# A change to a kernel

A Trainium2 kernel in raw Bass. Each change is traced through the code before it is run; then its result is given, and at the end why.

## The inputs

From the reference program:

~~~python
D_MODEL = 1024
BATCH = 1
SEQ = 256
DEPTH = 1
D_RNN = 1024
RNN_BLOCKS = 8
RNN_BLOCK_W = D_RNN // RNN_BLOCKS
CONV_W = 4
LRU_C = 8.0
N_HEADS = 8
HEAD_DIM = 128
D_ATTN = N_HEADS * HEAD_DIM
ROT_DIM = HEAD_DIM // 4
ROPE_THETA = 500000.0
DILATED_GROUPS = ((128, 1), (512, 4), (2048, 16))
NEG_INF = -1e30
IN_WIDTHS = (D_RNN, D_RNN, D_ATTN, D_ATTN, D_ATTN, D_ATTN, D_MODEL, D_MODEL)
D_IN = sum(IN_WIDTHS)
IN_SPLITS = [int(s) for s in np.cumsum(IN_WIDTHS)[:-1]]
NORM_EPS = 1e-6
DEPTH_2 = 2
PLE_DIM = 256
D_FF = 2816
EPS = 1e-6
ROPE_THETA_2 = 10000.0
RET_THETA = 10000.0
N_NORMS = 7
A_HEADS = 4
A_DK = 128
A_DV = 128
A_CHUNK = 64
B_Q_HEADS = 8
B_KV_HEADS = 2
B_HEAD_DIM = 64
B_WINDOW = 128
B_BLOCK = 128
C_HEADS = 4
C_DK = 256
C_DV = 512
C_CHUNK = 128
N_EVEN = (DEPTH_2 + 1) // 2
N_ODD = DEPTH_2 // 2
A_KW = A_HEADS * A_DK
A_VW = A_HEADS * A_DV
B_QW = B_Q_HEADS * B_HEAD_DIM
B_KW = B_KV_HEADS * B_HEAD_DIM
EVEN_IN = 2 * A_KW + 2 * A_VW + B_QW + 2 * B_KW
def setup_inputs(seed=0):
    out = dict(first_inputs(seed))
    for name, value in second_inputs(seed + 1).items():
        if name != "x":
            out[name + "_2"] = value
    return out
def setup_inputs(seed=0):
    import zlib
    import numpy as np
    out = dict(_drawn_inputs(seed))
    spreads = {}
    factors = {'g_norm': 8.0,
     'b_mod': 4.484,
     'b_gate': 27.388,
     'conv_b': 7.419,
     'b_a': 63.762,
     'b_x': 50.495,
     'hgrn_lb_2': 6.031}
    for name, (base, spread) in spreads.items():
        noise = np.random.default_rng([zlib.crc32(name.encode()), seed]).standard_normal(out[name].shape)
        drawn = base * np.exp(spread * noise) if base else spread * noise
        out[name] = __import__('jax').numpy.asarray(drawn.astype(out[name].dtype))
    for name, factor in factors.items():
        out[name] = (out[name] * factor).astype(out[name].dtype)
    return out
~~~

## The kernel

This version passes the check below. Parts that the changes do not touch are left out, as marked.

~~~python
import math
from contextlib import ExitStack
import numpy as np
import concourse.bass as bass
from concourse import mybir
from concourse.alu_op_type import AluOpType as ALU
F32 = mybir.dt.float32
F32R = mybir.dt.float32r
I32 = mybir.dt.int32
ACT = mybir.ActivationFunctionType
AX_X = mybir.AxisListType.X
P = 128
SEQ, D = 256, 1024
TOK = SEQ // P
KC = D // P
UNIT = 2048
RING = 4
BANK = 512
# ... lines 19 to 22 left out
CONV_W = 4
# ... lines 24 to 29 left out
A_HEADS, A_CHUNK = 4, 64
B_HEADS, B_HD, B_KV = 8, 64, 2
C_HEADS, C_DK, C_DV = 4, 256, 512
FREQ1, FREQB, FREQC = ROT1 // 2, B_HD // 2, C_DK // 2
FREQS = FREQ1 + FREQB + FREQC
ROPE1 = slice(0, FREQ1)
ROPEB = slice(FREQ1, FREQ1 + FREQB)
ROPEC = slice(FREQ1 + FREQB, FREQS)
# ... lines 38 to 45 left out
def raw_of(u):
    return u + N_MOD1 + (N_MOD2 if u >= U_GATE else 0)
G_Q, G_K, G_XZ0, G_V, G_ZA, G_XZ1, G_GR, G_GA, G_OA, G_OR, G_WO = range(11)
SLOTS = 8 * 11
HEAD_SLOT = 38
GATE_R, GATE_I = (33, 57), (35, 59)
# ... lines 52 to 57 stand in the diff
    COL[_name] = _at
    _at += _n
N_COLS = _at
def build(nc, io):
    with ExitStack() as ctx:
        def sem(name):
            return ctx.enter_context(nc.semaphore(name))
# ... lines 65 to 76 left out
        xn = sb("xn", [P, TOK, D])
        feed_hi = sb("feed_hi", [P, KC, SEQ], F32R)
        feed_lo = sb("feed_lo", [P, KC, SEQ], F32R)
# ... lines 80 to 99 left out
        pre_rs = sb("pre_rs", [P, TOK])
# ... lines 101 to 103 left out
        ssm = sb("ssm", [P, 4, 4])
        msm = sb("msm", [P, 4, 4])
        rsm = sb("rsm", [P, 4, 4])
# ... lines 107 to 192 left out
        qcT = sb("qcT", [P, KC, SEQ])
        kcT = sb("kcT", [P, KC, SEQ])
        feed2_hi = placed("feed2_hi", [P, KC, SEQ], F32R, pool_at)
        feed2_lo = placed("feed2_lo", [P, KC, SEQ], F32R, pool_at + 4 * KC * SEQ)
        vc = sb("vc", [P, TOK, C_HEADS, C_DV])
        sgc = sb("sgc", [P, TOK, C_HEADS, C_DV])
        att_c = sb("att_c", [P, C_HEADS, 3 * P])
        ropec_a = sb("ropec_a", [P, C_HEADS, 2, FREQC])
        ropec_b = sb("ropec_b", [P, C_HEADS, 2, FREQC])
        acc = [ctx.enter_context(nc.psum_tensor(f"acc{t}", [P, 2 * BANK], F32)) for t in range(TOK)]
        turn = ctx.enter_context(nc.psum_tensor("turn", [P, 2, BANK], F32))
        aux = ctx.enter_context(nc.psum_tensor("aux", [P, 2, BANK], F32))
# ... lines 205 to 208 left out
        even_loaded, odd_loaded = sem("even_loaded"), sem("odd_loaded")
# ... lines 210 to 220 left out
        mix_ready = sem("mix_ready")
        acc_free = [sem(f"acc_free{t}") for t in range(TOK)]
        turned = [sem(f"turned{i}") for i in range(2)]
        moved = [sem(f"moved{i}") for i in range(2)]
        fed_hi = sem("fed_hi")
        staged_act, staged_dve = sem("staged_act"), sem("staged_dve")
# ... lines 227 to 239 left out
        rnn_fed, rnn_fed_hi = sem("rnn_fed"), sem("rnn_fed_hi")
        max_ready = sem("max_ready")
        scores_ready, scores_read = sem("scores_ready"), sem("scores_read")
        probs_ready, probs_turned, probs_moved = sem("probs_ready"), sem("probs_turned"), sem("probs_moved")
        mixed, mixed_read = sem("mixed"), sem("mixed_read")
        gate_zeroed, gate_bias = sem("gate_zeroed"), sem("gate_bias")
# ... lines 246 to 251 stand in the diff
        sb_ready, swa_p, sink_in, sink_exp = sem("sb_ready"), sem("swa_p"), sem("sink_in"), sem("sink_exp")
        sq_ready, sqm_ready, rstdm_ready, silu_ready, gated = (
            sem("sq_ready"), sem("sqm_ready"), sem("rstdm_ready"), sem("silu_ready"), sem("gated"))
        ple_gate, ple_mul, ple_hi, ple_lo = sem("ple_gate"), sem("ple_mul"), sem("ple_hi"), sem("ple_lo")
        def lanes(t):
            return slice(P * t, P * t + P)
# ... lines 258 to 265 left out
        gates_at = []
        block = ctx.enter_context(nc.Block())
        @block.scalar
        def _(act):
            n = {"u": 0, "e": [0, 0], "first": 0, "used": 0, "tb": 0, "ss": 0, "h": 0, "ple": 0, "mix": 0, "pre": 0}
            def hi(times=1, it=None):
                for _ in range(times):
                    u = n["u"]
                    n["u"] += 1
                    if u >= U_TOTAL:
                        return
                    more = 0 if it is None else it
                    act.wait_ge(loaded[u % RING], more * 16 + 16 * (raw_of(u) // RING + 1))
                    if u >= RING:
                        act.wait_ge(unit_used, more * RING + (u - RING + 1))
                    act.activation(whi[:, u % RING, :], raw[:, u % RING, :], ACT.Copy).then_inc(hi_ready, 1)
            def sums(t, units=RING, it=None):
                n["e"][t] += 1
                if t == 0:
                    n["first"] += 1
                    act.wait_ge(first_sums, n["first"] if it is None else it + n["first"])
                else:
                    n["used"] += units
                    act.wait_ge(unit_used, n["used"] if it is None else it * RING + n["used"])
            def mix():
                n["mix"] += 1
                act.wait_ge(mix_ready, n["mix"])
            def square_sum(src, junk):
                i = n["ss"] % 4
                n["ss"] += 1
                act.activation(junk, src, ACT.Square, accum_out=ss[:, i:i + 1]).then_inc(ss_ready, 1)
            def pre_square(t, junk):
                act.activation(junk, h[:, t, :], ACT.Square, accum_out=pre_ss[:, t:t + 1]).then_inc(pre_sums, 1)
            def pre_scale(t):
                n["pre"] += 1
                act.wait_ge(pre_rstd, n["pre"])
            def next_turn(it=None):
                b, k = n["tb"] % 2, n["tb"] // 2
                n["tb"] += 1
                act.wait_ge(turned[b], (0 if it is None else it) + (k + 1))
                return b
            def feed(dst, t, parts=2):
                for i in range(parts):
                    b = next_turn()
                    act.activation(dst[:, 4 * i:4 * i + 4, lanes(t)],
                                   turn[:, b, :].rearrange("p (c s) -> p c s", c=4), ACT.Copy).then_inc(fed_hi, 1)
# ... lines 312 to 317 left out
            act.activation(c_act[:, :], cols[:, COL["c"]:COL["c"] + KC], ACT.Silu).then_inc(c_ready, 1)
# ... lines 319 to 322 left out
            act.activation(tiny[:, 2, :], tiny[:, 1, :], ACT.Exp, scale=-1.0).then_inc(lam_exp, 1)
# ... lines 324 to 577 left out
            def even():
# ... lines 579 to 581 left out
                for t in range(TOK):
                    pre_scale(t)
                    sums(t)
                    act.activation(xn[:, t, 0:BANK], acc[t][:, 0:BANK], ACT.Identity,
                                   scale=pre_rs[:, t:t + 1]).then_inc(staged_act, 1)
                    act.activation(xn[:, t, BANK:D], acc[t][:, BANK:D], ACT.Silu,
                                   scale=pre_rs[:, t:t + 1]).then_inc(acc_free[t], 1)
# ... lines 589 to 592 left out
                for t in range(TOK):
                    sums(t)
                    act.activation(sga2[:, t, :, :], acc[t][:, BANK:D].rearrange("p (a d) -> p a d", a=A_HEADS),
                                   ACT.Silu, scale=pre_rs[:, t:t + 1]).then_inc(silu_ready, 1)
                    act.activation(va[:, t, :], acc[t][:, 0:BANK], ACT.Identity, scale=pre_rs[:, t:t + 1])\
                        .then_inc(acc_free[t], 1)
                    if t == 0:
                        act.wait_ge(moved[0], n["tb"] // 2)
                        act.wait_ge(moved[1], n["tb"] // 2)
# ... lines 602 to 609 left out
                act.activation(ks[:, :, :], ff[:, :, :], ACT.Exp, scale=-1.0).then_inc(ea_ready, 1)
                act.wait_ge(ebd_in, 1)
                act.activation(ebd[:, :, :], ebd[:, :, :], ACT.Exp).then_inc(ea_ready, 1)
                sums(0)
                act.activation(vb[:, 0, :], acc[0][:, BANK + P:BANK + 2 * P], ACT.Identity,
                               scale=pre_rs[:, 0:1]).then_inc(v_ready, 1)
                act.activation(xn[:, 0, 0:BANK + P], acc[0][:, 0:BANK + P], ACT.Identity,
                               scale=pre_rs[:, 0:1]).then_inc(acc_free[0], 1)
                hi(2)
                hi()
                sums(1, units=3)
                act.activation(vb[:, 1, :], acc[1][:, BANK + P:BANK + 2 * P], ACT.Identity,
                               scale=pre_rs[:, 1:2]).then_inc(v_ready, 1)
                act.activation(xn[:, 1, 0:BANK + P], acc[1][:, 0:BANK + P], ACT.Identity,
                               scale=pre_rs[:, 1:2]).then_inc(acc_free[1], 1)
                for t in range(TOK):
                    n["tb"] += 2
                for i in range(B_HEADS + 1):
                    if i < B_HEADS:
                        act.wait_ge(sb_ready, i + 1)
                        act.activation(s2[:, i % 2, 0:P], s2[:, i % 2, 0:P], ACT.Exp, bias=nm[:, i, 0:1],
                                       accum_out=den[:, i, 0:1])
                        act.activation(s2[:, i % 2, P:], s2[:, i % 2, P:], ACT.Exp, bias=nm[:, i, 1:2],
                                       accum_out=den[:, i, 1:2]).then_inc(swa_p, 1)
                    if i >= 1:
                        b = next_turn()
                        if i >= 3:
                            act.wait_ge(mixed, HEADS + i - 2)
                        act.activation(pt2[:, (i - 1) % 2, :], turn[:, b, 0:3 * P], ACT.Copy).then_inc(moved[b], 1)
                act.wait_ge(sink_in, 1)
                act.activation(esink[:, :, :], esink[:, :, :], ACT.Exp).then_inc(sink_exp, 1)
                for t in range(TOK):
                    n["e"][t] += 1
                    mix()
                    act.activation(xn[:, t, 0:BANK], acc[t][:, 0:BANK], ACT.Square).then_inc(sq_ready, 1)
                for t in range(TOK):
                    feed(feed_hi, t)
                mixer_end(U_EVEN_OUT, [ymix[:, t, :] for t in range(TOK)])
            def odd():
# ... lines 649 to 696 stand in the diff
            ffn(True, 0)
            embedding(0)
            ffn(False, 1)
            odd()
            ffn(True, 1)
            embedding(1)
        @block.sync
        def _(sp):
# ... lines 705 to 709 left out
            for r in range(N_MOD1):
                if r >= RING:
                    wait_mod(sp, r - RING)
                sp.dma_start(raw[:, r % RING, :], io["units"][r]).then_inc(loaded[r % RING], 16)
            for j in range(RING):
                wait_mod(sp, N_MOD1 - RING + j)
                sp.dma_start(raw[:, j, :], io["units"][N_MOD1 + j]).then_inc(loaded[j], 16)
# ... lines 717 to 720 left out
            with sp.Fori(0, U_GATE // RING - 1) as it:
                for j in range(RING):
                    wait_rest(sp, j, it)
                    sp.dma_start(raw[:, j, :], io["units"][bass.ds(it * RING + (N_MOD1 + RING + j), 1)][0])\
                        .then_inc(loaded[j], 16)
            for j in range(N_MOD2):
                wait_rest(sp, U_GATE - RING + j)
                sp.dma_start(raw[:, j, :], io["units"][N_MOD1 + U_GATE + j]).then_inc(loaded[j], 16)
            for j in range(RING):
                wait_mod(sp, N_MOD1 + j)
                sp.dma_start(raw[:, j, :], io["units"][raw_of(U_GATE) + j]).then_inc(loaded[j], 16)
            with sp.Fori(0, U_TOTAL // RING - U_GATE // RING - 1) as it:
                for j in range(RING):
                    wait_rest(sp, U_GATE + j, it)
                    sp.dma_start(raw[:, j, :], io["units"][bass.ds(it * RING + (raw_of(U_GATE) + RING + j), 1)][0])\
                        .then_inc(loaded[j], 16)
            for u in range(U_TOTAL // RING * RING, U_TOTAL):
                wait_rest(sp, u - RING)
                sp.dma_start(raw[:, u % RING, :], io["units"][raw_of(u)]).then_inc(loaded[u % RING], 16)
            stages = 1 + 2 * 4
            for t in range(TOK):
                sp.wait_ge(normed, 2 * (TOK * (stages - 1) + t + 1))
                sp.dma_start(io["out"][lanes(t), :], h[:, t, :]).then_inc(stored, 16)
            sp.wait_ge(stored, 16 * TOK)
        @block.gpsimd
        def _(pool):
            n = {"step": 0, "ss": 0, "ssm": 0, "pre": 0}
            def step(ins):
                n["step"] += 1
                ins.then_inc(pool_step, 1)
# ... lines 751 to 770 left out
            def rstd_heads(i, heads, width):
                n["ssm"] += 1
                pool.wait_ge(sqm_ready, n["ssm"])
# ... lines 774 to 821 left out
        def _(dve):
            n = {"u": 0, "e": [0, 0], "first": 0, "used": 0, "tb": 0, "fed": 0, "rs": 0, "step": 0, "silu": 0,
                 "h": 0, "ple": 0, "post": 0, "pre": 0, "aux": 0, "att": 0}
            def mark(ins):
                n["step"] += 1
                ins.then_inc(dve_step, 1)
            def settle():
                dve.wait_ge(dve_step, n["step"])
            def lo(times=1, it=None):
                for _ in range(times):
                    u = n["u"]
                    n["u"] += 1
                    if u >= U_TOTAL:
                        return
                    dve.wait_ge(hi_ready, u + 1 if it is None else it * RING + (u + 1))
                    dve.tensor_tensor(wlo[:, u % RING, :], raw[:, u % RING, :],
                                      whi[:, u % RING, :].bitcast(F32), ALU.subtract).then_inc(lo_ready, 1)
            def sums(t, units=RING, it=None):
                n["e"][t] += 1
                if t == 0:
                    n["first"] += 1
                    dve.wait_ge(first_sums, n["first"] if it is None else it + n["first"])
                else:
                    n["used"] += units
                    dve.wait_ge(unit_used, n["used"] if it is None else it * RING + n["used"])
            def no_sums(t, units=RING):
                n["e"][t] += 1
                n["first" if t == 0 else "used"] += 1 if t == 0 else units
            def next_turn(it=None):
                b, k = n["tb"] % 2, n["tb"] // 2
                n["tb"] += 1
                dve.wait_ge(turned[b], k + 1 if it is None else it + (k + 1))
                return b
            def take(dst, b=None, columns=4 * P, groups=4):
                b = next_turn()
                src = turn[:, b, 0:columns]
                dve.tensor_copy(dst, src.rearrange("p (c s) -> p c s", c=groups) if groups > 1 else src)\
                    .then_inc(moved[b], 1)
                return b, (n["tb"] - 1) // 2 + 1
            def feed(dst, hi_part, t, parts=2):
                for i in range(parts):
                    b = next_turn()
                    n["fed"] += 1
                    dve.wait_ge(fed_hi, n["fed"])
                    part = (slice(None), slice(4 * i, 4 * i + 4), lanes(t))
                    dve.tensor_tensor(dst[part], turn[:, b, :].rearrange("p (c s) -> p c s", c=4),
                                      hi_part[part].bitcast(F32), ALU.subtract).then_inc(moved[b], 1)
# ... lines 869 to 903 left out
            def rotate(t, heads, half, table, a, b, width):
                x = xn[:, t, 0:heads * width].rearrange("p (a d) -> p a d", a=heads)[:, :, 0:2 * half]\
                    .rearrange("p a (i f) -> p a i f", i=2)
                cos4 = cos_t[:, t, table].rearrange("p (a i f) -> p a i f", a=1, i=1)
                sin3 = sin_t[:, t, table].rearrange("p (a f) -> p a f", a=1)
                mark(dve.tensor_tensor(a[:, :, :, :], x, cos4.to_broadcast([P, heads, 2, half]), ALU.mult))
                mark(dve.scalar_tensor_tensor(b[:, :, 0, :], x[:, :, 1, :], -1.0,
                                              sin3.to_broadcast([P, heads, half]), ALU.mult, ALU.mult))
                mark(dve.tensor_tensor(b[:, :, 1, :], x[:, :, 0, :], sin3.to_broadcast([P, heads, half]), ALU.mult))
                settle()
                dve.tensor_tensor(x, a[:, :, :, :], b[:, :, :, :], ALU.add).then_inc(staged_dve, 1)
# ... lines 915 to 1283 left out
            def even():
# ... lines 1285 to 1303 left out
                for a in range(A_HEADS):
                    ins = dve.tensor_tensor_scan(ff[:, a, :], reset_a[:, :], fT[:, a, :], 0.0, ALU.mult, ALU.add)
# ... lines 1306 to 1338 left out
                dve.wait_ge(acc_free[0], n["e"][0])
# ... lines 1340 to 1344 left out
                dve.wait_ge(acc_free[1], n["e"][1])
                rotate(1, B_HEADS + B_KV, FREQB, ROPEB, ropeb_a, ropeb_b, B_HD)
                for a in range(A_HEADS):
                    n["aux"] += 1
                    dve.wait_ge(aux_ready, n["aux"])
                    dve.copy_predicated(att_a[:, a, :], mask_a[:, :].bitcast(I32), aux[:, a % 2, 0:3 * P])\
                        .then_inc(aux_read, 1)
                take(qbT[:, :, lanes(1)])
                take(kbT[:, lanes(1)], columns=P, groups=1)
                for i in range(B_HEADS):
                    n["aux"] += 1
                    dve.wait_ge(aux_ready, n["aux"])
                    if i >= 2:
                        use = n["tb"] + i - 2
                        dve.wait_ge(turned[use % 2], use // 2 + 1)
                    s = s2[:, i % 2, :]
                    dve.scalar_tensor_tensor(s, aux[:, i % 2, 0:3 * P], B_HD ** -0.5, bias_b[:, :], ALU.mult, ALU.add)\
                        .then_inc(aux_read, 1)
                    dve.wait_ge(aux_read, n["aux"])
# ... lines 1364 to 1368 left out
                n["tb"] += B_HEADS
# ... lines 1370 to 1378 left out
                for t in range(TOK):
                    dve.wait_ge(sq_ready, t + 1)
                    dve.reduce_sum(ssm[:, t, 0:A_HEADS], xn[:, t, 0:BANK].rearrange("p (a d) -> p a d", a=A_HEADS), AX_X)\
                        .then_inc(sqm_ready, 1)
                dve.wait_ge(gated, TOK)
                for t in range(TOK):
# ... lines 1385 to 1389 left out
                    dve.wait_ge(rstdm_ready, t + 1)
                    for a in range(A_HEADS):
                        ins = dve.scalar_tensor_tensor(ymix[:, t, P * a:P * a + P], acc[t][:, P * a:P * a + P],
                                                       rsm[:, t, a:a + 1], sga2[:, t, a, :], ALU.mult, ALU.mult)
                        if a < A_HEADS - 1:
                            mark(ins)
                        if a == A_HEADS - 2:
                            settle()
                    ins.then_inc(acc_free[t], 1)
                for t in range(TOK):
                    feed(feed_lo, feed_hi, t)
                mixer_end(U_EVEN_OUT)
            def odd():
                feed(feed_lo, feed_hi, 1)
                def attend(a):
                    n["aux"] += 1
# ... lines 1406 to 1449 stand in the diff
            ffn(True, 0)
            embedding(0)
            ffn(False, 1)
            odd()
            ffn(True, 1)
            embedding(1)
        @block.tensor
        def _(pe):
            n = {"u": 0, "e": [0, 0], "tb": 0, "h": 0, "dve": 0, "act": 0, "aux": 0, "normed": 0}
            def ready(t, it=None):
                if n["e"][t]:
                    pe.wait_ge(acc_free[t], n["e"][t] if it is None else it + n["e"][t])
                n["e"][t] += 1
            def three(out, xh, xl, wh, wl, first, last):
                pe.matmul(out, xh, wh, start=first, stop=False)
                pe.matmul(out, xh, wl, start=False, stop=False)
                return pe.matmul(out, xl, wh, start=False, stop=last)
            def wide(u, i, t):
                s = u % RING
                for k in range(4):
                    c = 4 * (i % 2) + k
                    w = slice(BANK * k, BANK * k + BANK)
                    last = three(acc[t][:, BANK * (i // 2):BANK * (i // 2) + BANK], feed_hi[:, c, lanes(t)],
                                 feed_lo[:, c, lanes(t)], whi[:, s, w], wlo[:, s, w], c == 0, c == KC - 1)
                return last
            def narrow(u, t):
                s = u % RING
                for c in range(KC):
                    w = slice(256 * c, 256 * c + 256)
                    last = three(acc[t][:, BANK:BANK + 256], feed_hi[:, c, lanes(t)], feed_lo[:, c, lanes(t)],
                                 whi[:, s, w], wlo[:, s, w], c == 0, c == KC - 1)
                return last
            def deep(u, i, t, xh, xl, chunk, first, last):
                s = u % RING
                for k in range(2):
                    for half in range(2):
                        w = slice(D * k + BANK * half, D * k + BANK * half + BANK)
                        done = three(acc[t][:, BANK * half:BANK * half + BANK], xh[:, chunk + k, lanes(t)],
                                     xl[:, chunk + k, lanes(t)], whi[:, s, w], wlo[:, s, w],
                                     first and k == 0, last and k == 1)
                return done
            def unit(u, t, it=None):
                if t == 0:
                    wait_rest(pe, u, it)
            def ends(ins, t, last):
                if t == 1:
                    ins.then_inc(unit_used, 1)
                elif last:
                    ins.then_inc(first_sums, 1)
            def turns(parts, it=None):
                b, k = n["tb"] % 2, n["tb"] // 2
                n["tb"] += 1
                if k:
                    pe.wait_ge(moved[b], k if it is None else it + k)
                for i, part in enumerate(parts):
                    last = pe.transpose(turn[:, b, P * i:P * i + P], part, ident[:, :])
                last.then_inc(turned[b], 1)
            def all_moved(it=None):
                for use in (n["tb"] - 1, n["tb"] - 2):
                    pe.wait_ge(moved[use % 2], use // 2 + 1 if it is None else it + (use // 2 + 1))
            def feed_rows(rows, signal=None, name=None):
                if signal is not None:
                    n[name] += 1
                    pe.wait_ge(signal, n[name])
                turns(chunks(rows[:, 0:BANK]))
                turns(chunks(rows[:, BANK:D]))
            def feed_normed(rows):
                for half in (rows[:, 0:BANK], rows[:, BANK:D]):
                    n["normed"] += 1
                    pe.wait_ge(normed, n["normed"])
                    turns(chunks(half))
            def hooked(count, i, t):
                return i == (count - 2 if count == RING and t == 1 else count - 1)
            def group_wide(kinds, hooks, it=None):
                u0 = n["u"]
                n["u"] += len(kinds)
                for t in range(TOK):
                    ready(t, it)
                    for i, kind in enumerate(kinds):
                        if hooked(len(kinds), i, t):
                            hooks[t]()
                        unit(u0 + i, t, it)
                        ins = wide(u0 + i, i, t) if kind == "wide" else narrow(u0 + i, t)
                        ends(ins, t, i == len(kinds) - 1)
                    if t == 0 and len(kinds) and hooks[2] is not None:
                        hooks[2]()
            def group_deep(count, xh, xl, chunk, first, last, hooks):
                u0 = n["u"]
                n["u"] += count
                for t in range(TOK):
                    if first:
                        ready(t)
                    for i in range(count):
                        if hooked(count, i, t) and hooks[t] is not None:
                            hooks[t]()
                        unit(u0 + i, t)
                        ins = deep(u0 + i, i, t, xh, xl, chunk + 2 * i, first and i == 0, last and i == count - 1)
                        ends(ins, t, last and i == count - 1)
                    if t == 0 and hooks[2] is not None:
                        hooks[2]()
# ... lines 1550 to 1552 left out
            for i, part in enumerate(mod_pool + [mod_part]):
                if part is not mod_part:
                    pe.wait_ge(mod_pooled, i + 1)
                for f in range(2 * KC):
# ... lines 1557 to 1561 left out
                    last = pe.matmul(aux[:, 0, at:at + 1], part[:, P * f:P * f + P], ones[:, 0:1],
# ... lines 1563 to 1622 left out
            for s in range(SLOTS):
# ... lines 1624 to 1656 left out
                ins = wide(u, i, t) if g <= G_GA else deep(u, i, t, feed_hi, feed_lo, 2 * i, i == 0, i == 3)
# ... lines 1658 to 1689 left out
            def normed_rows():
                feed_normed(xn[:, 0, :])
            def even():
                def staged(t):
# ... lines 1694 to 1696 left out
                    pe.wait_ge(acc_free[t], n["e"][t])
                    turns(chunks(xn[:, t, BANK:D]))
                def rotated(t):
                    n["dve"] += 1
                    pe.wait_ge(staged_dve, n["dve"])
                    turns(chunks(xn[:, t, 0:BANK]))
                    turns([xn[:, t, BANK:BANK + P]])
                nothing = lambda: None
# ... lines 1705 to 1710 left out
                for a in range(A_HEADS):
                    n["aux"] += 1
                    if a >= 2:
                        pe.wait_ge(aux_read, n["aux"] - 2)
                    for col, keys, chunk in ((0, ks[:, a, 0:P], 0), (1, kx[:, a, 0:P], 1), (2, ky[:, a, :], 2),
                                             (3, kz[:, a, :], 3), (4, ks[:, a, P:], 2), (5, kx[:, a, P:], 3)):
                        last = pe.matmul(aux[:, a % 2, A_CHUNK * col:A_CHUNK * col + A_CHUNK], keys,
                                         qsT[:, a, A_CHUNK * chunk:A_CHUNK * chunk + A_CHUNK], start=True, stop=True)
                    last.then_inc(aux_ready, 1)
                rotated(1)
                all_moved()
                def swa_scores(i):
                    n["aux"] += 1
                    pe.wait_ge(aux_read, n["aux"] - 2)
                    at = slice(B_HD * (i // 4), B_HD * (i // 4) + B_HD)
                    pe.matmul(aux[:, i % 2, 0:P], qbT[at, i % 4, 0:P], kbT[at, 0:P], start=True, stop=True)
                    pe.matmul(aux[:, i % 2, P:3 * P], qbT[at, i % 4, P:], kbT[at, :], start=True, stop=True)\
                        .then_inc(aux_ready, 1)
                def mix(att, out, values, finals):
                    one = pe.matmul(acc[0][:, out], att[:, 0:P], values(0), start=True, stop=True)
                    if finals:
                        one.then_inc(mix_ready, 1)
                    pe.matmul(acc[1][:, out], att[:, P:2 * P], values(0), start=True, stop=False)
                    return pe.matmul(acc[1][:, out], att[:, 2 * P:], values(1), start=False, stop=True)
                first = n["tb"]
                pe.wait_ge(v_ready, TOK)
                for i in range(B_HEADS + 2):
                    if i < B_HEADS:
                        swa_scores(i)
                    if i < A_HEADS:
                        if i == 0:
                            for t in range(TOK):
                                ready(t)
                            pe.wait_ge(aux_read, n["aux"] - 1)
                        mix(att_a[:, i, :], slice(P * i, P * i + P), lambda t: va[:, t, P * i:P * i + P], False)\
# ... lines 1746 to 1749 left out
                    if i >= 2:
                        k = i - 2
                        use = first + k
                        pe.wait_ge(moved[use % 2], use // 2 + 1)
                        kv = slice(B_HD * (k // 4), B_HD * (k // 4) + B_HD)
                        mix(pt2[:, k % 2, :], slice(BANK + B_HD * k, BANK + B_HD * k + B_HD),
                            lambda t: vb[:, t, kv], k == B_HEADS - 1)\
                            .then_inc(mixed if k < B_HEADS - 1 else mix_ready, 1)
                for t in range(TOK):
                    pe.wait_ge(acc_free[t], n["e"][t])
                    feed_rows(ymix[:, t, :])
# ... lines 1761 to 1770 stand in the diff
                        for c in range(2):
                            pe.matmul(aux[:, a % 2, 0:SEQ], kcT[:, 2 * a + c, 0:P], qcT[:, 2 * a + c, :],
                                      start=(c == 0), stop=(c == 1))
                        for c in range(2):
# ... lines 1775 to 1807 stand in the diff
            embedding(0)
            ffn(False, 1)
            odd()
            ffn(True, 1)
            embedding(1)
def wide_units(w):
    t = w.shape[1] // BANK
    return w.reshape(2, 4, P, t, BANK).transpose(3, 0, 2, 1, 4).reshape(2 * t, P, UNIT)
def deep_units(w):
    return w.reshape(-1, 2, P, D).transpose(0, 2, 1, 3).reshape(-1, P, UNIT)
def ffn_units(w):
    return wide_units(w.reshape(D, 2, FF_TILES, 256).transpose(0, 2, 1, 3).reshape(D, 2 * FF))
def constants():
# ... lines 1821 to 1834 left out
    lg = np.log1p(-np.exp2(-5.0 - np.arange(C_HEADS)))
    decay = np.stack([turned_tiles(np.where(key <= query, np.exp((query - key) * x), 0.0) * C_DK ** -0.5)
                      for x in lg], axis=1)
    steps = np.arange(FREQC, dtype=np.float32) * np.float32(1 / (FREQC - 1))
# ... lines 1839 to 1844 left out
def kernel(**inputs):
# ... lines 1846 to 1856 left out
    units = [w_mod[:, 0:2 * D].reshape(-1, P, UNIT)] + [wide_units(w) for w in order]
    units += [deep_units(w) for w in (a["w_out_attn"][0], w_mod[:, 2 * D:], a["w_out_rnn"][0], a["w_o"][0])]
    kw = A_HEADS * P
    swa_q = even_in[:, 4 * kw:5 * kw].reshape(D, B_KV, B_HEADS // B_KV, B_HD).transpose(0, 2, 1, 3).reshape(D, kw)
    even_cols = [even_in[:, kw:2 * kw], even_in[:, 0:kw], even_in[:, 2 * kw:4 * kw], swa_q]
    even_kv = even_in[:, 5 * kw:].reshape(KC, P, 256).transpose(1, 0, 2).reshape(1, P, UNIT)
    for layer in range(2):
        units += [ffn_units(a["ffn1_w_in_2"][layer]), deep_units(a["ffn1_w_out_2"][layer])]
# ... lines 1865 to 1871 stand in the diff
    assert units.shape == (R_TOTAL, P, UNIT), units.shape
    arrays = dict(constants())
    arrays["units"] = units
    arrays["x"] = a["x"][0]
    arrays["cols"] = np.ascontiguousarray(np.concatenate(
# ... lines 1877 to 1898 left out
~~~

## The check

Each version is built for the chip and then run in the instruction-level simulator with its race detector on. The run must end, and the outputs must be finite and agree with the reference within bounds. A version can fail by a data race, a semaphore race, a deadlock, NaN or inf, wrong values, a read of memory that it has not written, or a refusal by the build. The simulator fills memory that was never written with NaN and refuses most reads of bytes that still belong to an earlier tile.

## Change 1, to the kernel above

~~~diff
--- before.py
+++ after.py
@@ -52,6 +52,11 @@
 RECURRENCE, MULT, SCAN = (39, 64), (40, 65), (42, 67)
 MOD2_SLOT, MOD2_UNITS, GATEB_SLOT = 57, (65, 66, 68, 69), 74
 MOD_POOL = (0, 3)
+ODD_Q, ODD_K, ODD_G0, ODD_G1, ODD_V0, ODD_V1, ODD_O0, ODD_O1 = range(8)
+RET_TURNS, RET_MIXES = (43, 48, 52, 57), (38, 43, 48, 52)
+RET_SQUARES, RET_OUT = (39, 44, 48, 53), (41, 46, 50, 55)
+ODD_TURNS = {7: 0, 12: 1, 15: 0, 20: 1}
+ODD_HEADS = {23: (0, 1), 25: (2, 3)}
 COL, _at = {}, 0
 for _name, _n in (("c", 8), ("g_norm", 8), ("b_mod", 16), ("conv_w", 32), ("conv_b", 8), ("b_a", 8),
                   ("b_x", 8), ("lam", 8), ("lb", 8)):
@@ -246,6 +251,7 @@
         gateb_ready, gateb_moved = sem("gateb_ready"), sem("gateb_moved")
         silu_done = sem("silu_done")
         v_ready = sem("v_ready")
+        ret_mixed, ret_taken = sem("ret_mixed"), sem("ret_taken")
         aux_ready, aux_read = sem("aux_ready"), sem("aux_read")
         f_sig, f_ready, logs_ready, b_ready = sem("f_sig"), sem("f_ready"), sem("logs_ready"), sem("b_ready")
         ea_ready, ebd_in, keys_ready = sem("ea_ready"), sem("ebd_in"), sem("keys_ready")
@@ -649,48 +655,52 @@
                 feed(feed_hi, 1)
                 load_gains(gpost, io["norm_g"][1, 3:4, :], post_loaded)
                 load_gains(gpre, io["norm_g"][1, 4:5, :], pre_loaded)
-                for which in range(6):
-                    for t in range(TOK):
-                        if which == 0:
-                            pre_scale(t)
-                        sums(t)
-                        if which < 2:
-                            act.activation(xn[:, t, :], acc[t][:, :], ACT.Identity, scale=pre_rs[:, t:t + 1])\
-                                .then_inc(acc_free[t], 1)
-                        elif which < 4:
-                            act.activation(vc[:, t, 2 * which - 4:2 * which - 2, :],
-                                           acc[t][:, :].rearrange("p (a d) -> p a d", a=2), ACT.Identity,
-                                           scale=pre_rs[:, t:t + 1])\
-                                .then_inc(acc_free[t], 1)
-                        else:
-                            act.activation(sgc[:, t, 2 * which - 8:2 * which - 6, :],
-                                           acc[t][:, :].rearrange("p (a d) -> p a d", a=2), ACT.Silu,
-                                           scale=pre_rs[:, t:t + 1])\
-                                .then_inc(acc_free[t], 1)
-                            gates_at.append(n["e"][t])
-                        if t == 0:
-                            hi(3)
-                        if which < 2:
-                            n["tb"] += 1
-                            b = next_turn()
-                            act.activation((qcT if which == 0 else kcT)[:, 4:8, lanes(t)],
-                                           turn[:, b, :].rearrange("p (c s) -> p c s", c=4), ACT.Copy)\
-                                .then_inc(moved[b], 1)
-                        if t == 0:
-                            hi()
-                for pair in range(2):
-                    for t in range(TOK):
-                        n["e"][t] += 1
-                        mix()
-                        i = TOK * pair + t
-                        act.activation(xn[:, t, 0:C_DV], acc[t][:, 0:C_DV], ACT.Square,
-                                       accum_out=ssm[:, i, 0:1])
-                        act.activation(xn[:, t, C_DV:], acc[t][:, C_DV:], ACT.Square,
-                                       accum_out=ssm[:, i, 1:2]).then_inc(sqm_ready, 1)
-                for pair in range(2):
-                    for t in range(TOK):
-                        feed(feed_hi if pair == 0 else feed2_hi, t)
-                hi(RING)
+                def evacuate(g, t):
+                    if g == ODD_Q:
+                        pre_scale(t)
+                    sums(t)
+                    heads = acc[t][:, :].rearrange("p (a d) -> p a d", a=2)
+                    if g in (ODD_Q, ODD_K):
+                        act.activation(xn[:, t, :], acc[t][:, :], ACT.Identity, scale=pre_rs[:, t:t + 1])\
+                            .then_inc(acc_free[t], 1)
+                    elif g in (ODD_G0, ODD_G1):
+                        first = 2 * (g - ODD_G0)
+                        act.activation(sgc[:, t, first:first + 2, :], heads, ACT.Silu, scale=pre_rs[:, t:t + 1])\
+                            .then_inc(acc_free[t], 1)
+                        gates_at.append(n["e"][t])
+                    else:
+                        first = 2 * (g - ODD_V0)
+                        act.activation(vc[:, t, first:first + 2, :], heads, ACT.Identity, scale=pre_rs[:, t:t + 1])\
+                            .then_inc(acc_free[t], 1)
+                def squares(k):
+                    act.wait_ge(ret_mixed, k + 1)
+                    t = k % TOK
+                    act.activation(xn[:, t, 0:C_DV], aux[:, 0, :], ACT.Square, accum_out=ssm[:, k, 0:1])
+                    act.activation(xn[:, t, C_DV:], aux[:, 1, :], ACT.Square, accum_out=ssm[:, k, 1:2])\
+                        .then_inc(sqm_ready, 1)
+                for s in range(8 * ODD_O1 + 2):
+                    g, j = s // 8, s % 8
+                    if s in RET_TURNS:
+                        k = RET_TURNS.index(s)
+                        if s % 8 == 0:
+                            evacuate(g - 1, 1)
+                        feed(feed2_hi if k < TOK else feed_hi, k % TOK)
+                    elif j == 0 and 1 <= g <= ODD_V1:
+                        evacuate(g - 1, 1)
+                    if s == 53:
+                        hi()
+                    if s in RET_SQUARES:
+                        squares(RET_SQUARES.index(s))
+                    if j == 4 and g <= ODD_V1:
+                        evacuate(g, 0)
+                    if s != 53 and g < ODD_O1 and j in (5, 6, 7) or j == 0 and g:
+                        hi()
+                    if s in ODD_TURNS:
+                        n["tb"] += 1
+                        b = next_turn()
+                        act.activation((qcT if s < 15 else kcT)[:, 4:8, lanes(ODD_TURNS[s])],
+                                       turn[:, b, :].rearrange("p (c s) -> p c s", c=4), ACT.Copy)\
+                            .then_inc(moved[b], 1)
                 mixer_end(U_ODD_OUT, [vc[:, t, 0:2, :].rearrange("p a d -> p (a d)") for t in range(TOK)])
             ffn(False, 0)
             even()
@@ -1406,44 +1416,48 @@
                     dve.wait_ge(aux_ready, n["aux"])
                     dve.tensor_tensor(att_c[:, a, :], aux[:, a % 2, 0:3 * P], decay[:, a, :], ALU.mult)\
                         .then_inc(aux_read, 1)
-                for which in range(6):
-                    for t in range(TOK):
-                        no_sums(t)
-                        if which < 2:
-                            dve.wait_ge(acc_free[t], n["e"][t])
-                            rotate(t, C_HEADS, FREQC, ROPEC, ropec_a, ropec_b, C_DK)
-                        if which == 3 and t == 0:
-                            dve.wait_ge(odd_loaded, 16 * 2)
-                            attend(0)
-                            attend(1)
-                        if which == 3 and t == 1:
-                            attend(2)
-                            attend(3)
-                        if t == 0:
-                            lo(3)
-                        if which < 2:
-                            take((qcT if which == 0 else kcT)[:, 0:4, lanes(t)])
-                            n["tb"] += 1
-                        if t == 0:
-                            lo()
-                for pair in range(2):
-                    for t in range(TOK):
-                        i = TOK * pair + t
-                        n["e"][t] += 1
-                        dve.wait_ge(rstdm_ready, TOK + i + 1)
-                        dve.wait_ge(gated, TOK + i + 1)
-                        for k in range(2):
-                            y = sgc[:, t, 2 * pair + k, :]
-                            ins = dve.scalar_tensor_tensor(y, acc[t][:, C_DV * k:C_DV * k + C_DV], rsm[:, i, k:k + 1], y,
-                                                           ALU.mult, ALU.mult)
-                            if k == 0:
-                                mark(ins)
-                                settle()
-                        ins.then_inc(acc_free[t], 1)
-                for pair in range(2):
-                    for t in range(TOK):
-                        feed(*((feed_lo, feed_hi) if pair == 0 else (feed2_lo, feed2_hi)), t)
-                lo(RING)
+                def turned_in(t):
+                    no_sums(t)
+                    dve.wait_ge(acc_free[t], n["e"][t])
+                    rotate(t, C_HEADS, FREQC, ROPEC, ropec_a, ropec_b, C_DK)
+                def gate_out(k):
+                    pair, t = k // TOK, k % TOK
+                    dve.wait_ge(rstdm_ready, TOK + k + 1)
+                    dve.wait_ge(gated, TOK + k + 1)
+                    for e in range(2):
+                        y = sgc[:, t, 2 * pair + e, :]
+                        ins = dve.scalar_tensor_tensor(y, aux[:, e, :], rsm[:, k, e:e + 1], y, ALU.mult, ALU.mult)
+                        if e == 0:
+                            mark(ins)
+                            settle()
+                    ins.then_inc(ret_taken, 1)
+                for s in range(8 * ODD_O1 + 2):
+                    g, j = s // 8, s % 8
+                    if s in ODD_TURNS and j == 4:
+                        take((qcT if s < 15 else kcT)[:, 0:4, lanes(ODD_TURNS[s])])
+                        n["tb"] += 1
+                    if j == 4 and g <= ODD_K:
+                        turned_in(0)
+                    elif j == 4 and g <= ODD_V1:
+                        no_sums(0)
+                    if s in RET_TURNS:
+                        k = RET_TURNS.index(s)
+                        feed(*((feed2_lo, feed2_hi) if k < TOK else (feed_lo, feed_hi)), k % TOK)
+                    if s in RET_OUT:
+                        gate_out(RET_OUT.index(s))
+                    if g < ODD_O1 and j in (6, 7) or j == 0 and g:
+                        lo(1 if j else 2)
+                    if j == 0 and g in (ODD_Q + 1, ODD_K + 1):
+                        turned_in(1)
+                    elif j == 0 and 1 <= g <= ODD_V1 + 1:
+                        no_sums(1)
+                    if s - 1 in ODD_HEADS:
+                        dve.wait_ge(odd_loaded, 16 * 2)
+                        for a in ODD_HEADS[s - 1]:
+                            attend(a)
+                    if s in ODD_TURNS and j != 4:
+                        take((qcT if s < 15 else kcT)[:, 0:4, lanes(ODD_TURNS[s])])
+                        n["tb"] += 1
                 mixer_end(U_ODD_OUT)
             ffn(False, 0)
             even()
@@ -1761,10 +1775,7 @@
                 all_moved()
                 group_deep(4, feed_hi, feed_lo, 0, True, True, [None, normed_rows, None])
             def odd():
-                nothing = lambda: None
-                def rotated(t):
-                    return lambda: feed_rows(xn[:, t, :], staged_dve, "dve")
-                def attend(heads):
+                def scores(heads):
                     for a in heads:
                         n["aux"] += 1
                         pe.wait_ge(aux_read, n["aux"] - 2)
@@ -1775,33 +1786,61 @@
                             last = pe.matmul(aux[:, a % 2, SEQ:3 * P], kcT[:, 2 * a + c, P:], qcT[:, 2 * a + c, P:],
                                              start=(c == 0), stop=(c == 1))
                         last.then_inc(aux_ready, 1)
-                def first_heads():
-                    all_moved()
-                    attend((0, 1))
+                def mix(k):
+                    pair, t = k // TOK, k % TOK
+                    if k == 0:
+                        pe.wait_ge(aux_read, n["aux"])
+                    else:
+                        pe.wait_ge(ret_taken, k)
+                    pe.wait_ge(acc_free[t], n["e"][t])
+                    for e in range(2):
+                        a = 2 * pair + e
+                        last = pe.matmul(aux[:, e, :], att_c[:, a, P * t:P * t + P], vc[:, 0, a, :],
+                                         start=True, stop=(t == 0))
+                        if t == 1:
+                            last = pe.matmul(aux[:, e, :], att_c[:, a, 2 * P:], vc[:, 1, a, :], start=False, stop=True)
+                    last.then_inc(ret_mixed, 1)
+                def turned_out(k):
+                    pair, t = k // TOK, k % TOK
+                    pe.wait_ge(ret_taken, k + 1)
+                    uses[k] = n["tb"], n["tb"] + 1
+                    feed_rows(sgc[:, t, 2 * pair:2 * pair + 2, :].rearrange("p a d -> p (a d)"))
+                def fed(k):
+                    for use in uses[k]:
+                        pe.wait_ge(moved[use % 2], use // 2 + 1)
                 all_moved()
-                group_wide(["wide"] * 4, [lambda: feed_normed(xn[:, 1, :]), rotated(0), all_moved])
-                group_wide(["wide"] * 4, [rotated(1), rotated(0), None])
-                group_wide(["wide"] * 4, [rotated(1), nothing, None])
-                group_wide(["wide"] * 4, [first_heads, lambda: attend((2, 3)), None])
-                group_wide(["wide"] * 4, [nothing, nothing, None])
-                group_wide(["wide"] * 4, [nothing, nothing, None])
-                pe.wait_ge(aux_read, n["aux"])
-                for pair in range(2):
-                    for t in range(TOK):
+                uses, u0 = {}, n["u"]
+                n["u"] += 8 * RING
+                for s in range(8 * (ODD_O1 + 1)):
+                    g, t, i = s // 8, s // 4 % 2, s % 4
+                    u = u0 + RING * g + i
+                    if i == 0 and g <= ODD_O0:
                         ready(t)
-                        for k in range(2):
-                            a, out = 2 * pair + k, acc[t][:, C_DV * k:C_DV * k + C_DV]
-                            last = pe.matmul(out, att_c[:, a, P * t:P * t + P], vc[:, 0, a, :], start=True, stop=(t == 0))
-                            if t == 1:
-                                last = pe.matmul(out, att_c[:, a, 2 * P:], vc[:, 1, a, :], start=False, stop=True)
-                        last.then_inc(mix_ready, 1)
-                for pair in range(2):
-                    for t in range(TOK):
-                        pe.wait_ge(acc_free[t], n["e"][t] - 1 + pair)
-                        feed_rows(sgc[:, t, 2 * pair:2 * pair + 2, :].rearrange("p a d -> p (a d)"))
-                all_moved()
-                group_deep(4, feed_hi, feed_lo, 0, True, False, [None, None, None])
-                group_deep(4, feed2_hi, feed2_lo, 0, False, True, [None, normed_rows, None])
+                    if s == 3:
+                        feed_normed(xn[:, 1, :])
+                    if s == 4:
+                        all_moved()
+                    if s in ODD_TURNS:
+                        feed_rows(xn[:, ODD_TURNS[s], :], staged_dve, "dve")
+                    if s in ODD_HEADS:
+                        if ODD_HEADS[s][0] == 0:
+                            all_moved()
+                        scores(ODD_HEADS[s])
+                    if s in RET_TURNS:
+                        turned_out(RET_TURNS.index(s))
+                    if s in RET_MIXES:
+                        mix(RET_MIXES.index(s))
+                    if i == 0 and g >= ODD_O0:
+                        fed(2 * (g - ODD_O0) + t)
+                    if s == 8 * ODD_O1 + 6:
+                        normed_rows()
+                    unit(u, t)
+                    if g <= ODD_V1:
+                        ins = wide(u, i, t)
+                    else:
+                        xh, xl = (feed2_hi, feed2_lo) if g == ODD_O0 else (feed_hi, feed_lo)
+                        ins = deep(u, i, t, xh, xl, 2 * i, g == ODD_O0 and i == 0, g == ODD_O1 and i == 3)
+                    ends(ins, t, i == 3 and g != ODD_O0)
             ffn(False, 0)
             even()
             ffn(True, 0)
@@ -1865,7 +1904,10 @@
         if layer == 0:
             units += [wide_units(w) for w in even_cols] + [even_kv, deep_units(a["even_w_out_2"][0])]
         else:
-            units += [wide_units(a["odd_w_in_2"][0]), deep_units(a["odd_w_out_2"][0])]
+            odd_in = a["odd_w_in_2"][0]
+            qk, vg = 2 * C_HEADS * C_DK, C_HEADS * C_DV
+            odd_cols = [odd_in[:, 0:qk], odd_in[:, qk + vg:], odd_in[:, qk:qk + vg]]
+            units += [wide_units(w) for w in odd_cols] + [deep_units(a["odd_w_out_2"][0])]
         units += [ffn_units(a["ffn2_w_in_2"][layer]), deep_units(a["ple_w_proj_2"][layer]),
                   deep_units(a["ffn2_w_out_2"][layer]), deep_units(a["ple_w_gate_2"][layer])]
     units = np.concatenate(units)
~~~

### Trace

1. Hunks in order.
 - Constants: group order Q, K, G0, G1, V0, V1, O0, O1, plus slot tables indexed by s = 8g + 4t + i.
 - Semaphores: `ret_mixed`, `ret_taken` are added.
 - ScalarE `odd`: evacuations of `acc[t]` by slot, `squares` reads both `aux` banks, `feed` into `feed2_*` for pair 0 and `feed_*` for pair 1, `hi` by slot.
 - VectorE `odd`: `turned_in`, `gate_out` from `aux` into `sgc`, `feed`, `lo`, `attend` by slot.
 - TensorE `odd`: one loop over 64 slots; the retention mix moves from `acc` to `aux`; `ready`, `mix`, `turned_out`, `fed`.
 - Host: odd input columns reordered to q,k then gates then values.

2. Host order. `qk = 2*4*256 = 2048` columns give Q and K (8 units). `odd_in[:, qk + vg:]` gives 2048 gate columns (G0, G1), and `qk:qk + vg` gives V0, V1. Each 1024 columns are 4 wide units, so 24 in all, then 8 deep units for O0 and O1. `evacuate` writes `sgc` for g = 2, 3 and `vc` for g = 4, 5. The order matches.

3. Unit counts. `hi` fires at j = 5, 6, 7 for g = 0..6 and at j = 0 for g = 1..7, with s = 53 served by its own line: 28 calls. The removed code had 6·4 + `hi(RING)` = 28. `lo` fires at j = 6, j = 7 and twice at j = 0: 4·7 = 28, against 6·4 + 4. The counts agree.

4. Is `aux` free when the first mix writes it? Scores run at s = 23 and s = 25, with `attend` on VectorE at s = 24 and 26 raising `aux_read`. `mix(0)` at s = 38 does `pe.wait_ge(aux_read, n["aux"])`, covering all four heads, and that also covers `att_c`. Later mixes wait `ret_taken` ≥ k, raised by the second op of `gate_out(k-1)`, after a `settle()` for the first. `gate_out` waits `rstdm_ready`, whose producer helper waits `sqm_ready`, raised by `squares`. Thus ScalarE and VectorE do not meet in the same `aux` bank, a case the Trainium skill's page on PSUM calls a collision even for two reads. This closes.

5. Does writing `feed_hi` early for pair 1 damage V1's matmuls? `feed` at s = 52 waits `turned` from `turned_out(2)`, issued at TensorE s = 52, after the last wide matmul of V1 at s = 47. The Trainium skill's tensor engine page states that MATMULs start and complete in program order, and the transposes are matmuls. Closed.

6. What does `n["e"][t]` mean on TensorE? `ready(t)` waits `acc_free[t]` ≥ e and then does `n["e"][t] += 1`. Let E be the value at entry to `odd`. After the claim for group g the count is E + g + 1, and `acc_free[t]` reaches that number only when group g's sums in `acc[t]` have been evacuated. The other users agree: VectorE's `turned_in` calls `no_sums(t)` and then waits `acc_free[t]` ≥ e for exactly the evacuation just counted, so the semaphore cannot run ahead without breaking that wait.

7. First trip of `mix`, k = 0, s = 38, g = 4, t = 0 in the loop (j = 6 is t = 1, i = 2). `ready(0)` for g = 4 ran at s = 32, so e[0] = E + 5. `pe.wait_ge(acc_free[t], n["e"][t])` asks for the fifth evacuation of tile 0, V0. ScalarE does `evacuate(4, 0)` at its s = 36, after `first_sums` from TensorE s = 35. Satisfiable, and it makes `vc[:, 0, 0:2]` written.

8. Middle trip, k = 1, s = 43, g = 5. For tile 1, `ready(1)` last ran at s = 36 for g = 4; the next is at s = 44. So e[1] = E + 5, asking for V0's tile 1, evacuated at ScalarE s = 40. Satisfiable; `vc[:, 1, 0:2]` is covered.

9. Third trip, k = 2, s = 48, g = 6, i = 0. The loop body begins
 `if i == 0 and g <= ODD_O0: ready(t)`
 With g = 6 = `ODD_O0`, `ready(0)` runs first: it waits for `acc_free[0]` ≥ E + 6 (V1, tile 0, evacuated at ScalarE s = 44), then sets e[0] = E + 7. `turned_out(1)` follows, satisfied by `gate_out(1)` at VectorE s = 46. Then `mix(2)` has t = 2 % 2 = 0 and executes `pe.wait_ge(acc_free[t], n["e"][t])` with the new value E + 7.

10. Who raises `acc_free[0]` to E + 7? In `odd`, ScalarE raises it only in `evacuate`, called for g ≤ `ODD_V1`, so six times per tile. The retention steps now raise `ret_taken` in place of `acc_free`. The seventh count belongs to the output projection in `acc[0]`, taken after `ends(ins, t, i == 3 and g != ODD_O0)` raises `first_sums` at s = 59 of TensorE's own queue. Those matmuls stand behind the wait at s = 48. `mixer_end` lies in lines left out, but it cannot be reached early: ScalarE at s = 48 evacuates V1 tile 1, feeds, and goes on to `squares(2)` at its `RET_SQUARES` slot s = 48, which waits `ret_mixed` ≥ 3.

11. Step 10 misplaced one slot: `RET_SQUARES` is (39, 44, 48, 53), and s = 48 is indeed the third entry, so `squares(2)` waits `ret_mixed` ≥ 3, which `mix(2)` alone would raise. VectorE goes on to `gate_out(2)` at s = 50, waiting `rstdm_ready` for the sums that `squares(2)` would give. Hence TensorE waits for `acc_free[0]`, whose producer waits on TensorE, and both other engines are held too. The cycle does not depend on timing.

12. Trip k = 3, s = 52, would repeat it on tile 1: `ready(1)` for g = 6 runs first, giving e[1] = E + 7. The 38 and 43 slots escape because their `ready` had claimed a group already complete.

13. Weighing: `aux` ordering, feeds, host order and unit counts close. The wait in `mix(2)` asks for the evacuation of sums not yet issued on the same queue, on every schedule. The forecast is a hang in the odd layer at s = 48, before any output is stored.

Verdict before the run: it deadlocks (chance of passing: 3 in 100).

### Result

The version deadlocked.

~~~text
DeadlockException: Deadlock detected!
simulate(): machine quiescent with 30 timeline(s) still parked — deadlock:
  core 0 I-1300: parked on SemWait { wait: SyncWait { sync_type: semaphore, id: 177, ant_name: Some("ret_mixed"), wait_mode: sem_ge_imm, wait_value: Some(3), wait_reg: None }, receive_overhead_ns: 8 }
  core 0 I-1820: parked on SemWait { wait: SyncWait { sync_type: semaphore, id: 193, ant_name: Some("sqm_ready"), wait_mode: sem_ge_imm, wait_value: Some(5), wait_reg: None }, receive_overhead_ns: 35 }
[cut]
~~~

## Trying a fix

Steps 9 and 10 found it: `mix(2)` waits for the claim `ready(0)` just made. `ret_mixed` ≥ 3 is `squares(2)`; `sqm_ready` ≥ 5, two from `even` plus three, is likely Pool's. The rest is cut. Subtracting `pair` asks for V1's evacuation and mends step 12's `mix(3)` too.

~~~diff
--- before.py
+++ after.py
@@ -1793,5 +1793,5 @@
                     else:
                         pe.wait_ge(ret_taken, k)
-                    pe.wait_ge(acc_free[t], n["e"][t])
+                    pe.wait_ge(acc_free[t], n["e"][t] - pair)
                     for e in range(2):
                         a = 2 * pair + e
~~~

Pair 0 still asks for E + 5; pair 1 now asks for E + 6, raised at ScalarE s = 44 and 48, so V1 in `vc` is complete. Traced on, `hi` at s = 53 needs only TensorE's s = 52, and `turned_out(3)` follows `gate_out(3)`; no second cycle appears. The remaining risk lies in left-out lines: `mixer_end`, Pool's use of `gates_at`, and what shares bytes with `feed2_hi` once it is written at s = 43. Chance of passing: 86 in 100.

The patched version passed the check.

The pass confirms the cure; the patched version was not run on a chip. `ready(t)` has already waited for E + 6 on each trip of pair 1, so the wait adds no order there. Claiming after `mix` would also do. "needs only TensorE's s = 52" is false: `hi` also waits for `loaded`, and its place in the unit count at entry rests on left-out lines.

## Why change 1 failed

The deciding rule is in the code: a wait must not need an increment that depends, directly or through other engines, on work behind that wait in its own queue. A chip would hang too, since the count never comes; not run there. The earlier kernel claimed `acc` with `ready(t)` immediately before mixing, so its wait used the count before the increment.

The trace in hindsight. The deciding step is step 9, with step 10's count of six evacuations per tile.

Step 11 is false in "Step 10 misplaced one slot": step 10 had already put `squares(2)` at s = 48, the third entry of `RET_SQUARES`.

Step 11's "VectorE goes on to `gate_out(2)` at s = 50" is unproved. `lo(2)` at s = 48 comes earlier, and ScalarE's `hi()` at s = 48 stands after the blocked `squares(2)`. If the unit counts were equal at entry, which left-out lines decide, VectorE stops there. Either way the cycle stands.

Step 7's "t = 0 in the loop" is false: at s = 38 the loop's t is 1, as the step's own bracket says, and 0 is the t inside `mix(0)`. Step 12's repeat at s = 52 is sound.

To carry over. When a schedule is interleaved by slot and a wait uses a running claim counter, recompute the counter on every trip, including one where the next claim has just been made in the same slot, and ask whether its producer, or work that the producer waits for, sits behind the wait.
